# A change to a kernel

A Trainium2 kernel in Tile for eight cores. Each change is traced through the code before it is run; then its result is given, and at the end why.

## The inputs

From the reference program:

~~~python
D_MODEL = 1024
BATCH = 1
SEQ = 256
DEPTH = 2
SGU_CHUNK = 128
SGU_GROUPS = 4
SGU_WIDTH = 512
SGU_GROUP_W = SGU_WIDTH // SGU_GROUPS
SSM_WIDTH = 512
SSM_GROUP = 16
SSM_GROUPS = SSM_WIDTH // SSM_GROUP
SSM_STATE = 64
DT_MIN = 0.001
DT_MAX = 0.1
ATT_HEADS = 8
HEAD_DIM = 64
ATT_WIDTH = ATT_HEADS * HEAD_DIM
MOBA_BLOCK = 256
MOBA_TOPK = 3
Q_CHUNK = 128
N_BRANCH = 3
IN_COLS = 2 * SGU_WIDTH + SSM_WIDTH + 3 * ATT_WIDTH + N_BRANCH * D_MODEL
D_FF = -(-8 * D_MODEL // (3 * 256)) * 256
DN_ALPHA = (2 * DEPTH) ** 0.25
DN_BETA = (8 * DEPTH) ** -0.25
LN_EPS = 1e-5
NEG_INF = -1e30
kernel_name = "gated_hybrid_gmlp_s5_moba_deepnorm"
~~~

The reference program's inputs, by name, type and shape, before any split over the cores:

~~~text
x: bfloat16 [1, 256, 1024]
w_in: bfloat16 [2, 1024, 6144]
sgu_ln_g: bfloat16 [2, 512]
sgu_ln_b: bfloat16 [2, 512]
sgu_w: bfloat16 [2, 4, 128, 128]
sgu_b: bfloat16 [2, 4, 128]
ssm_lambda_re: bfloat16 [2, 32, 64]
ssm_lambda_im: bfloat16 [2, 32, 64]
ssm_log_dt: bfloat16 [2, 32]
ssm_b_re: bfloat16 [2, 32, 64, 16]
ssm_b_im: bfloat16 [2, 32, 64, 16]
ssm_c_re: bfloat16 [2, 32, 16, 64]
ssm_c_im: bfloat16 [2, 32, 16, 64]
ssm_d: bfloat16 [2, 512]
glu_w: bfloat16 [2, 512, 512]
glu_b: bfloat16 [2, 512]
w_branch_a: bfloat16 [2, 512, 1024]
w_branch_b: bfloat16 [2, 512, 1024]
w_branch_c: bfloat16 [2, 512, 1024]
w_out: bfloat16 [2, 1024, 1024]
ln1_g: bfloat16 [2, 1024]
ln1_b: bfloat16 [2, 1024]
ffn_w1: bfloat16 [2, 1024, 2816]
ffn_w3: bfloat16 [2, 1024, 2816]
ffn_w2: bfloat16 [2, 2816, 1024]
ln2_g: bfloat16 [2, 1024]
ln2_b: bfloat16 [2, 1024]
~~~

## The kernel

This version passes the check below. Parts that the changes do not touch are left out, as marked.

~~~python
import numpy as np
import ml_dtypes
from concourse import bass, mybir
BF = mybir.dt.bfloat16
F = mybir.dt.float32
ALU = mybir.AluOpType
AF = mybir.ActivationFunctionType
X = mybir.AxisListType.X
ALL = ("core_a", "core_b", "hbm")
ALPHA = 4.0 ** 0.25
EPS = 1e-5
MAGIC = 12582912.0
TWO_PI = 6.2831845
HID = (118, 117, 117)
# ... lines 15 to 23 left out
def _consts():
# ... lines 25 to 33 left out
    mult = np.concatenate([np.arange(5), 4.0 * np.arange(64)]).astype(np.float32)
    mult = np.broadcast_to(mult, (128, 69))
    cb = np.concatenate([ident, tril_t, 2 * ident, mult], 1).astype(ml_dtypes.bfloat16)
    return cb, al.astype(ml_dtypes.bfloat16)
def kernel(tc, ins, outs):
    nc = tc.nc
    out = outs[0]
    V, S, T, G, D = nc.vector, nc.scalar, nc.tensor, nc.gpsimd, nc.sync
    cb_np, al_np = _consts()
    cb_d, al_d = nc.inline_tensor(cb_np, name="cb_d"), nc.inline_tensor(al_np, name="al_d")
    pid = D.partition_id()
    with tc.sbuf_pool(name="sb", bufs=1) as P, tc.psum_pool(name="ps", bufs=1) as PP:
        cnt = [0]
        loc = [None]
        def sb(shape, dt=F, name="t", pool=None):
            cnt[0] += 1
            if pool is None and loc[0] is not None:
                loc[0] += 1
                return P.tile(shape, dt, name=f"{name}_{cnt[0]}", tag=f"loc{loc[0]}", bufs=1)
            return (pool or P).tile(shape, dt, name=f"{name}_{cnt[0]}")
# ... lines 54 to 61 left out
        def psf(shape):
            cnt[0] += 1
            return view(PP.tile([128, 512], F, name=f"pf_{cnt[0]}", tag="pf", bufs=5), shape)
# ... lines 65 to 67 left out
        def dma(eng, out, in_, slow=False):
            eng.dma_start(out=out, in_=in_, **({"allow_slow_non_contiguous": True} if slow else {}))
        W = [dict() for _ in range(2)]
# ... lines 71 to 76 left out
        def pieces(l, nm):
# ... lines 78 to 86 left out
            elif nm == "glu":
                yield t[:], ins["glu_w"][l].rearrange("(p s) n -> p s n", s=4)
            elif nm in ("wa", "wb", "wc"):
                yield t[:], ins["w_branch_" + nm[1]][l].rearrange("(p s) n -> p s n", s=4)
            elif nm == "out":
                yield t[:], ins["w_out"][l].rearrange("(p s) n -> p s n", s=8)
            elif nm in ("ffn_w1", "ffn_w3"):
                src = ins[nm][l].rearrange("(k p) n -> p k n", p=128)
                for k in (0, 4):
                    yield t[:, k:k + 4, :], src[:, k:k + 4, :]
            else:
                rows = ins["ffn_w2"][l].rearrange("(R m) n -> R (m n)", m=352)
# ... lines 99 to 101 left out
                yield t[117:118, :, 0, :], rows[:, 351 * 128:352 * 128].unsqueeze(0)
        def load(l, *names, dep=None):
            for nm in names:
                for dst, src in pieces(l, nm):
                    if dep is not None and dst.shape[0] > 1:
                        G.tensor_copy(dst[0:1, 0, 0:1], dep)
                    D.dma_start(out=dst, in_=src)
# ... lines 109 to 131 stand in the diff
        D.dma_start(out=sgw[:], in_=ins["sgu_w"].rearrange("l o t s -> t (l o) s"))
        sgb = sb([1, 2, 128], BF, "sgb")
        D.dma_start(out=sgb[:], in_=ins["sgu_b"].rearrange("l o t -> o l t"))
        sgn = sb([128, 2, 2, 64], BF, "sgn")
# ... lines 136 to 144 stand in the diff
        gown = sb([128, 2, 2], BF, "gown")
        lnw = sb([128, 3, 2, 128], BF, "lnw")
        for v, pre in enumerate(("ln1", "ln2")):
            dma(D, gown[:, v, :], ins[f"{pre}_g"][:, bass.ds(pid * 128, 128)].rearrange("l c -> c l"), True)
            for i, sfx in enumerate("gb"):
                o = (v * 2 + i) * 16
                D.dma_start(out=lnr[o:o + 16, :], in_=ins[f"{pre}_{sfx}"].rearrange("l (k p) -> (l k) p", p=128))
        fgb = W[0]["ffn_w1"][:].rearrange("p k n -> p (k n)")[:, 0:2048].rearrange("p (i n) -> p i n", i=2)
# ... lines 153 to 156 left out
        scr = sb([1, 1], F, "scr")
        S.activation(scr[:], ones[0:1, 0:1], AF.Exp)
        ones_f = sb([128, 128], F, "ones_f")
        G.memset(ones_f[:], 1.0)
        mhalf = sb([128, 2])
        G.memset(mhalf[:], -0.5)
        AB = sb([128, 4, 4, 2, 32], BF, "AB")
        QA = sb([128, 4, 5, 2, 32], BF, "QA")
        G.memset(AB[:], 0.0)
# ... lines 166 to 173 left out
        def warm(n, src=None):
            src = wtile[:] if src is None else src
            for _ in range(n):
                T.matmul(wps[:, 0:256], lhsT=wtile[0:src.shape[0], 0:128], rhs=src, start=True, stop=True)
# ... lines 178 to 184 left out
        def xcopy(h, k4, eng):
            (eng.copy if eng is S else eng.tensor_copy)(xT[:, k4 * 4:k4 * 4 + 4, h * 128:(h + 1) * 128], xpt[h, k4])
        dt, gb, ri = sb([128, 4]), sb([64, 2]), sb([128, 2, 4])
        x1, x2, x3 = sb([128, 4]), sb([128, 4]), sb([128, 4])
# ... lines 189 to 194 left out
        def prep_c():
# ... lines 196 to 204 left out
        def prep_common():
            bc5 = lambda a: a.unsqueeze(2).to_broadcast([128, 4, 5])
            m5 = mult[:, 0:5].unsqueeze(1).to_broadcast([128, 4, 5])
            S.activation(dt[:], ldb[:], AF.Exp)
            G.tensor_tensor(x3[:], lrb[:], dt[:], ALU.mult)
            G.tensor_tensor(rarg[:], bc5(x3[:]), m5, ALU.mult)
            S.activation(rn[:], rarg[:], AF.Exp)
            den, w1 = sb([128, 4]), sb([128, 4])
            L1, L2 = sb([128, 2, 4]), sb([128, 2, 4])
            V.tensor_tensor(den[:], lrb[:], lrb[:], ALU.mult)
            V.tensor_tensor(w1[:], lib[:], lib[:], ALU.mult)
            V.tensor_tensor(den[:], den[:], w1[:], ALU.add)
# ... lines 217 to 219 left out
            V.tensor_tensor(L2[:, 0], lib[:], den[:], ALU.mult)
            V.tensor_copy(L2[:, 1], L1[:, 0])
            V.scalar_tensor_tensor(x1[:], lib[:], 1.0 / (2 * np.pi), dt[:], ALU.mult, ALU.mult)
            V.tensor_scalar(x2[:], x1[:], MAGIC, MAGIC, ALU.add, ALU.subtract)
            V.tensor_tensor(x1[:], x1[:], x2[:], ALU.subtract)
            V.tensor_tensor(angs[:, 0], bc5(x1[:]), m5, ALU.mult)
            V.tensor_scalar(angs[:, 1], angs[:, 0], 0.25, None, ALU.add)
# ... lines 227 to 233 stand in the diff
            V.tensor_scalar(tr[:], ang[:], MAGIC, MAGIC, ALU.add, ALU.subtract)
            m, q, q2 = sb([128, 4]), sb([128, 2, 4]), sb([128, 2, 4])
            bc2 = lambda a: a.unsqueeze(1).to_broadcast([128, 2, 4])
            V.tensor_tensor(A[:, 0], rn[:], trs[:, 1], ALU.mult)
            V.tensor_tensor(A[:, 1], rn[:], trs[:, 0], ALU.mult)
            G.tensor_scalar(A[:, 2], A[:, 1], -1.0, None, ALU.mult)
            V.tensor_scalar(m[:], A[:, 0, :, 1], -1.0, None, ALU.add)
            V.tensor_tensor(q2[:], L2[:], bc2(A[:, 1, :, 1]), ALU.mult)
            V.tensor_tensor(q[:], L1[:], bc2(m[:]), ALU.mult)
            V.tensor_tensor(q[:], q[:], q2[:], ALU.add)
            u1, u2 = sb([128, 2, 4, 4]), sb([128, 2, 4, 4])
            qb = q[:].unsqueeze(3).to_broadcast([128, 2, 4, 4])
            for u, c in ((u1, 0), (u2, 1)):
                V.tensor_tensor(u[:], A[:, c, :, 0:4].unsqueeze(1).to_broadcast([128, 2, 4, 4]), qb, ALU.mult)
            V.tensor_tensor(wn[:, 0], u1[:, 0], u2[:, 1], ALU.subtract)
            V.tensor_tensor(wn[:, 1], u1[:, 1], u2[:, 0], ALU.add)
        def prep_tables():
            V.tensor_tensor(ang[:], ang[:], tr[:], ALU.subtract)
            S.activation(tr[:], ang[:], AF.Sin, scale=TWO_PI)
            G.tensor_copy(rt[:, :, :, 1:64], rn[:, :, 4:5].unsqueeze(2).to_broadcast([128, 4, 2, 63]))
        def cmul(E, xr, xi, yn, N, dst, conj_neg, l):
# ... lines 255 to 265 left out
        def prep_ab(E, l):
            cmul(E, Bt[0], Bt[1], wn, 4, AB, False, l)
        def prep_qa(E, l):
            cmul(E, Cc[:, 0], Cc[:, 1], A, 5, QA, True, l)
        def prep_pt(l):
            pt = psb([64, 8, 128])
            for n in range(4):
                for c in range(2):
                    for j in range(2):
                        T.transpose(pt[32 * j:32 * j + 32, 2 * n + c, :], AB[:, 2 * l + j, n, c, :], ident)
            (S.copy if l else V.tensor_copy)(PT[l][:], pt)
        def prep_kt(l):
            kp = psf([64, 4, 32])
            for j in range(2):
                for n in range(4):
                    for c in range(2):
                        T.matmul(kp[32 * j:32 * j + 32, n, :], lhsT=AB[:, 2 * l + j, n, c, :], rhs=QA[:, 2 * l + j, 0, c, :],
                                 start=c == 0, stop=c == 1)
            for j in range(2):
                b = slice(32 * j, 32 * j + 32)
                S.copy(KT[l][b, 1:4, b], kp[b, 1:4, :])
                V.scalar_tensor_tensor(KT[l][b, 0, b], ident[b, b], dcol[b, l:l + 1], kp[b, 0, :], ALU.mult, ALU.add)
        WT = []
        def prep_sgu():
            for l in range(2):
                pt = psb([128, 128])
                T.transpose(pt, sgw[:, l, :], ident)
                wt = sb([128, 128], BF, "sguT", pool=P)
                V.tensor_tensor(wt[:], pt, tril, ALU.mult)
                WT.append(wt)
        gb2 = sb([128, 2, 2, 8, 2], BF, "gb2")
        ghalf = sb([128, 2, 2])
        def prep_ln():
            pt = psb([128, 2, 2, 16])
            T.transpose(pt.rearrange("p a b c -> p (a b c)"), lnr[:], ident[0:64, 0:64])
# ... lines 301 to 307 stand in the diff
            n = t.shape[2]
            p = psf([2, n])
            for k in range(8):
                T.matmul(p, lhsT=gb2[:, v, l, k, :], rhs=t[:, k, :], start=k == 0, stop=k == 7)
            r = sb([2, n], BF, "cs", pool=P)
            S.copy(r[:], p)
            CS[lw, nm] = r
        E = []
        for l in range(2):
            e = {}
            if l:
                e = {nm: E[0][nm] for nm in ("h0", "h1", "h2", "mg", "x1", "y", "ba", "bb", "bc")}
            for nm in ("st_s", "st_1", "st_2"):
                e[nm] = sb([128, 8, 4], F, nm)
            for nm in ("y", "ba", "bb", "bc")[4 * l:]:
                e[nm] = sb([128, 4, 256], BF, "x" + nm)
            for nm in ("x2", "mg", "x1")[:3 - 2 * l]:
                e[nm] = sb([128, 8, 256], BF, "x" + nm)
            for i in range(3 * (1 - l)):
                e[f"h{i}"] = sb([HID[i], 8, 256], BF, f"h{i}")
            E.append(e)
        shared = list({id(t): t[:] for e in E for t in e.values()}.values())
        with tc.collective(replica_groups=[list(range(8))], shared_outs=shared, sems=26) as cc:
            sems = list(cc.sems)
            def send(dst, src, pat):
                s = sems.pop()
                kw = {"sizes": {"q": 16}} if "(q s)" in pat else {}
                inc = cc.remote_dma_broadcast_einops(dst, src, remote_sem=s, repeat=pat, **kw)
                return lambda: cc.wait_inc(s, inc, acquire=[dst])
            FULL, SPLIT = "R p f -> S p R f", "R (q s) f -> S (R q) s f"
# ... lines 338 to 346 left out
            def ln_diag(ex, rs, var):
# ... lines 348 to 350 left out
                S.activation(dg[:, 1], ident, AF.Copy, scale=rs[:, 1:2])
# ... lines 352 to 354 left out
            def ln_rows(ms, sd, dg):
                pbc = psf([128, 256])
                for h in range(2):
                    T.matmul(pbc[:, 128 * h:128 * h + 128], lhsT=ones_f[:], rhs=dg[:, h], start=True, stop=True)
                pr = psb([2, 2, 128])
                for h in range(2):
                    T.transpose(pr[:, h, :], ms[:, h, :], ident)
                rbc, rows = sb([128, 256], F, "rbc"), sb([2, 256], BF, "rows")
                S.copy(rbc[:], pbc)
                V.tensor_copy(rows[:], pr.rearrange("p a b -> p (a b)"))
                return rows, rbc
            def own_xn(tok, ex, rs):
                xn = sb([128, 2, 128], F, "xn")
                for h in range(2):
                    V.tensor_scalar(xn[:, h], tok[:, h], ex[:, h:h + 1], rs[:, h:h + 1], ALU.subtract, ALU.mult)
                return xn
# ... lines 371 to 387 stand in the diff
                rk = sb([128, 2, 128], BF, "rk")
                S.copy(rk[:], tok)
                return wx, ws, rk
            lnwa = sb([128, 3, 2, 128], BF, "lnwa")
            st = {}
            class Layer:
# ... lines 394 to 402 stand in the diff
                    if self.fold:
                        T.matmul(p, lhsT=CS[self.l, nm][:], rhs=st["rows"][:], start=False, stop=True)
                def sa_mm(self):
                    psa = self.psa = psf([128, 2, 128])
                    for h in range(2):
                        for k in range(8):
                            T.matmul(psa[:, h, :], lhsT=st["xT"][:, k, h * 128:(h + 1) * 128], rhs=self.w["sa"][:, k, :],
                                     start=k == 0 and (h == 0 or not self.fold), stop=k == 7 and not self.fold)
                    if self.fold:
                        for h in range(2):
                            T.matmul(psa[:, h, :], lhsT=st["rows"][:, h * 128:(h + 1) * 128], rhs=CS[self.l, "sa"][:],
                                     start=False, stop=h == 1)
                def z_evac(self):
                    zT = sb([64, 256], BF, "zT")
                    if self.fold:
                        V.tensor_tensor(zT[:], self.pzu[0:64, :], st["rbc"][0:64, :], ALU.mult)
                    else:
                        S.copy(zT[:], self.pzu[0:64, :])
                    self.zT, self.zv = zT, zT[:].rearrange("p (k t) -> p t k", t=4)
                def qk_evac(self):
                    qT, kT = self.qT, self.kT = sb([64, 256], BF, "qT"), sb([64, 256], BF, "kT")
                    if self.fold:
                        rbc = st["rbc"]
                        V.scalar_tensor_tensor(qT[:], self.pqk[0:64, :], 0.125, rbc[0:64, :], ALU.mult, ALU.mult)
                        V.tensor_tensor(kT[:], self.pqk[64:128, :], rbc[64:128, :], ALU.mult)
                    else:
                        S.activation(qT[:], self.pqk[0:64, :], AF.Copy, scale=0.125)
                        S.copy(kT[:], self.pqk[64:128, :])
                def u_evac(self):
                    uT = self.uT = sb([64, 256], F, "uT")
                    src = self.pzu[64:128, :]
                    if self.fold:
                        V.tensor_tensor(uT[:], src, st["rbc"][64:128, :], ALU.mult)
                        src = uT[:]
                    self.u_src = src
                def u_gelu(self):
                    S.activation(self.uT[:], self.u_src, AF.Gelu_apprx_tanh)
                def sv_gelu(self):
                    vg, sq, s4 = sb([128, 2, 64]), sb([128, 64], BF), sb([128, 4])
# ... lines 442 to 448 left out
                def v_evac(self):
                    vat = self.vat = sb([128, 2, 64], BF, "vat")
                    for h in range(2):
                        S.activation(vat[:, h], self.psa[:, h, 64:128], AF.Copy, scale=st["rs"][:, h:h + 1] if self.fold else 1.0)
                def ssm_in(self):
                    self.Sp = [psf([128, 2, 64]) for _ in range(2)]
                    for j in range(2):
                        b = slice(32 * j, 32 * j + 32)
                        for c in range(2):
                            for t in range(4):
                                T.matmul(self.Sp[j][:, c, :], lhsT=PT[self.l][b, (3 - t) * 2 + c, :], rhs=self.zv[b, t, :],
                                         start=t == 0, stop=t == 3)
                def ssm_mod(self):
# ... lines 462 to 471 left out
                def ssm_scan(self):
# ... lines 473 to 480 left out
                    V.tensor_tensor(H[:, :, 1], ma[:, :, 1], mb[:, :, 0], ALU.add)
                    self.H = H
                def y_intra(self):
                    yp = self.yp = psf([64, 4, 64])
                    for t2 in range(4):
                        for t in range(t2 + 1):
                            T.matmul(yp[:, t2, :], lhsT=KT[self.l][:, t2 - t, :], rhs=self.zv[:, t, :],
                                     start=t2 == 0 and t == 0, stop=False)
                def y_inter(self):
                    for c in range(2):
                        for t2 in range(4):
                            for j in range(2):
                                T.matmul(self.yp[32 * j:32 * j + 32, t2, 1:64], lhsT=QA[:, 2 * self.l + j, t2 + 1, c, :],
                                         rhs=self.H[:, j, c, 0:63], start=False, stop=t2 == 3 and c == 1)
                def y_out(self):
                    yT = self.yT = sb([64, 256], BF, "yT")
                    S.activation(yT[:].rearrange("p (k t) -> p t k", t=4), self.yp, AF.Gelu_apprx_tanh)
                    self.w_y = send(self.e["y"][:], yT[:], SPLIT)
                def glu(self):
                    self.w_y()
# ... lines 501 to 506 stand in the diff
                    self.wb = send(self.e["bb"][:], bbT[:], SPLIT)
# ... lines 508 to 521 stand in the diff
                        T.matmul(pm[:, h, :], lhsT=ones[0:1, :], rhs=sgb[:, l, :], start=False, stop=True)
                    V.tensor_tensor(baT[:], self.uT[:], pm.rearrange("p a b -> p (a b)"), ALU.mult)
                    self.wa = send(self.e["ba"][:], baT[:], SPLIT)
                def scores(self):
                    sc = self.sc = psf([128, 384])
                    for lo, n, h in ((0, 128, 0), (128, 256, 1)):
                        T.matmul(sc[:, lo:lo + n], lhsT=ident, rhs=al[:, lo:lo + n], start=True, stop=False)
                        T.matmul(sc[:, lo:lo + n], lhsT=self.qT[:, h * 128:(h + 1) * 128], rhs=self.kT[:, 0:n], start=False, stop=True)
                def amax(self):
                    nm = self.nm = sb([128, 2])
                    V.tensor_reduce(nm[:, 0:1], self.sc[:, 0:128], X, ALU.max, negate=True)
                    V.tensor_reduce(nm[:, 1:2], self.sc[:, 128:384], X, ALU.max, negate=True)
                def aexp(self):
                    pe, rsum = self.pe, self.rsum = sb([128, 384], BF, "pe"), sb([128, 2])
                    for h, sl in ((0, slice(0, 128)), (1, slice(128, 384))):
                        S.activation(pe[:, sl], self.sc[:, sl], AF.Exp, bias=self.nm[:, h:h + 1], accum_out=rsum[:, h:h + 1])
                def anorm(self):
                    rinv, pe = sb([128, 2]), self.pe
                    V.reciprocal(rinv[:], self.rsum[:])
                    for h, sl in ((0, slice(0, 128)), (1, slice(128, 384))):
                        V.tensor_scalar(pe[:, sl], pe[:, sl], rinv[:, h:h + 1], None, ALU.mult)
                def atrans(self):
# ... lines 544 to 551 stand in the diff
                    T.matmul(po[:, 1, :], lhsT=vat[:, 0, :], rhs=pT[:, 1, :], start=True, stop=False)
                    T.matmul(po[:, 1, :], lhsT=vat[:, 1, :], rhs=pT[:, 2, :], start=False, stop=True)
                    bcT = sb([64, 256], BF, "bcT")
                    S.copy(bcT[:], po.rearrange("p a b -> p (a b)"))
                    self.wc = send(self.e["bc"][:], bcT[:], SPLIT)
                def gate_mm(self, nm):
                    n = "g%d" % "abc".index(nm)
                    self.gp[nm] = self.proj(n)
                    self.corr(n, self.gp[nm])
                def gate_act(self, nm):
                    g = self.g[nm] = sb([128, 256], F, "gt")
                    if self.fold:
                        V.tensor_tensor(g[:], self.gp[nm], st["rbc"][:], ALU.mult)
                        S.activation(g[:], g[:], AF.Tanh, scale=0.5)
                    else:
                        S.activation(g[:], self.gp[nm], AF.Tanh, scale=0.5)
                    if nm == "b":
                        G.tensor_scalar(g[:], g[:], 0.5, 0.5, ALU.mult, ALU.add)
                def branch(self, nm):
                    getattr(self, "w" + nm)()
                    p = psf([128, 256])
                    for s in range(4):
                        T.matmul(p, lhsT=self.w["w" + nm][:, s, :], rhs=self.e["b" + nm][:, s, :], start=s == 0, stop=s == 3)
                    m = sb([128, 256], F, "m" + nm)
                    if nm == "b":
                        V.tensor_tensor(m[:], self.g[nm][:], p, ALU.mult)
                    else:
                        V.scalar_tensor_tensor(m[:], self.g[nm][:], 1.0, p, ALU.add, ALU.mult)
                    return m
                def w_out(self):
                    psT = psf([128, 256])
# ... lines 583 to 798 stand in the diff
                e = L.e
                for i in range(3):
                    L.wh[i]()
                    for h in range(2):
                        for k in range(8):
                            T.matmul(pf2[h], lhsT=e[f"h{i}"][:, k, h * 128:(h + 1) * 128], rhs=W[1]["w2"][0:HID[i], k, i, :],
                                     start=i == 0 and k == 0, stop=i == 2 and k == 7)
                r, s4, sq = sb([128, 2, 128], BF, "rl"), sb([128, 4]), sb([128, 128])
                for h in range(2):
                    V.scalar_tensor_tensor(r[:, h], pf2[h], rh[:, h:h + 1], L.x1r[:, h], ALU.mult, ALU.add, accum_out=s4[:, h:h + 1])
                    S.activation(sq[:], r[:, h], AF.Square, accum_out=s4[:, 2 + h:3 + h])
                w_s = send(e["st_2"][:], s4[:], FULL)
                w_x = send(e["x2"][:], r[:].rearrange("p a b -> p (a b)"), FULL)
                w_s()
                ex, rs, _ = moments(e["st_2"][:], 1024)
# ... lines 814 to 816 left out
                dst = [xs[:, h, :] for h in range(2)]
                src = [e["x2"][:, :, h * 128:(h + 1) * 128] for h in range(2)]
# ... lines 819 to 825 left out
~~~

## The check

Each version is built for the chip and then run in the instruction-level simulator with its race detector on. The run must end, and the outputs must be finite and agree with the reference within bounds. A version can fail by a data race, a semaphore race, a deadlock, NaN or inf, wrong values, a read of memory that it has not written, or a refusal by the build. The simulator fills memory that was never written with NaN and refuses most reads of bytes that still belong to an earlier tile. Tile gives a tile its slot at its first write; tiles of one tag take their slots in the order in which the code first writes them, while other ready work may be reordered; a deadlock over slots is found when the kernel is built.

## Change 1, to the kernel above

~~~diff
--- before.py
+++ after.py
@@ -109,23 +109,22 @@
         cb = sb([128, 453], BF, "cb")
         ident, tril, ident2, mult = cb[:, 0:128], cb[:, 128:256], cb[:, 256:384], cb[:, 384:453]
         xs = sb([128, 2, 1024], BF, "xs")
-        D.dma_start(out=xs[:, 0, :], in_=ins["x"][0, 0:128, :])
-        D.dma_start(out=cb[:], in_=cb_d[:, :])
-        D.dma_start(out=xs[:, 1, :], in_=ins["x"][0, 128:256, :])
         lrb, lib, ldb = (sb([128, 4], BF, n) for n in ("lr", "li", "ld"))
         for g in range(2):
             src = ins["ssm_log_dt"].rearrange("l (j g) -> g (l j)", g=2)[g:g + 1, :]
             dma(S, ldb[64 * g:64 * g + 64, :], src.to_broadcast([64, 4]), True)
         dma(D, lib[:], ins["ssm_lambda_im"].rearrange("l (j g) p -> (g p) (l j)", g=2), True)
         dma(D, lrb[:], ins["ssm_lambda_re"].rearrange("l (j g) p -> (g p) (l j)", g=2), True)
-        load(0, "zu", "sa")
+        D.dma_start(out=cb[:], in_=cb_d[:, :])
+        D.dma_start(out=xs[:, 0, :], in_=ins["x"][0, 0:128, :])
         Bt = [sb([128, 4, 16], BF, "Bt") for _ in range(2)]
+        Cn = sb([64, 2, 2, 64], BF, "Cn")
         for c, nm in enumerate(("ssm_b_re", "ssm_b_im")):
             D.dma_start(out=Bt[c][:], in_=ins[nm].rearrange("l (j g) p h -> (g p) (l j) h", g=2))
-        Cn = sb([64, 2, 2, 64], BF, "Cn")
         for c, nm in enumerate(("ssm_c_re", "ssm_c_im")):
-            D.dma_start(out=Cn[:, :, c, :], in_=ins[nm].rearrange("l g h p -> (g h) l p"))
-        load(0, "qk")
+            dma(S, Cn[:, :, c, :], ins[nm].rearrange("l g h p -> (g h) l p"))
+        D.dma_start(out=xs[:, 1, :], in_=ins["x"][0, 128:256, :])
+        load(0, "zu", "sa", "qk")
         al = sb([128, 384], BF, "al")
         D.dma_start(out=al[:], in_=al_d[bass.ds(pid, 1), :, :].rearrange("o p n -> (o p) n"))
         sgw = sb([128, 2, 128], BF, "sgw")
@@ -136,9 +135,9 @@
         for i, nm in enumerate(("sgu_ln_g", "sgu_ln_b")):
             D.dma_start(out=sgn[:, i, :, :], in_=ins[nm].rearrange("l c -> (l c)").unsqueeze(0).to_broadcast([128, 128]).rearrange("p (l c) -> p l c", l=2))
         dcol, gbcol = sb([64, 2], BF, "dcol"), sb([64, 2], BF, "gbcol")
-        dma(D, dcol[:], ins["ssm_d"].rearrange("l c -> c l"), True)
-        dma(D, gbcol[:], ins["glu_b"].rearrange("l c -> c l"), True)
-        load(0, "g0", "g2", "g1", "glu", "wc", "wa", "wb", "out")
+        dma(S, dcol[:], ins["ssm_d"].rearrange("l c -> c l"), True)
+        dma(S, gbcol[:], ins["glu_b"].rearrange("l c -> c l"), True)
+        load(0, "glu", "g0", "g2", "wa", "wc", "g1", "wb", "out")
         xo = sb([128, 2, 128], BF, "xo")
         D.dma_start(out=xo[:], in_=ins["x"][0, :, bass.ds(pid * 128, 128)].rearrange("(h p) n -> p h n", p=128))
         lnr = sb([64, 128], BF, "lnr")
@@ -227,7 +226,8 @@
             V.tensor_scalar(trs[:], angs[:], MAGIC, MAGIC, ALU.add, ALU.subtract)
             V.tensor_tensor(angs[:], angs[:], trs[:], ALU.subtract)
             S.activation(trs[:], angs[:], AF.Sin, scale=TWO_PI)
-            xcopy(1, 1, V)
+            xcopy(0, 0, V)
+            xcopy(0, 1, V)
             mb = mult[:, 5:69].unsqueeze(1).to_broadcast([128, 4, 64])
             V.tensor_tensor(ang[:, 0], x1[:].unsqueeze(2).to_broadcast([128, 4, 64]), mb, ALU.mult)
             V.tensor_scalar(ang[:, 1], ang[:, 0], 0.25, None, ALU.add)
@@ -301,7 +301,7 @@
             dst = gb2[:].rearrange("p v l k i -> p v (l k) i")
             S.activation(dst[:, :, :, 0], pt[:, :, 0, :], AF.Copy, scale=-1.0)
             S.copy(dst[:, :, :, 1], pt[:, :, 1, :])
-            G.tensor_copy(ghalf[:], gown[:])
+            G.tensor_scalar(ghalf[:], gown[:], 0.5, None, ALU.mult)
         CS = {}
         def colsums(l, v, lw, nm):
             t = W[lw][nm]
@@ -371,17 +371,22 @@
             def own_x(xn, n):
                 for i, op in ((0, ALU.mult), (1, ALU.add)):
                     G.tensor_tensor(xn[:], xn[:], lnwa[:, n, i].unsqueeze(1).to_broadcast([128, 2, 128]), op)
-            def tail(rT, v, wn_x, wn_st, l):
-                rg, sq, st = sb([128, 256], BF, "rg"), sb([128, 256], BF, "rsq"), sb([128, 4])
-                V.tensor_scalar(rg[:], rT[:], ghalf[:, v, l:l + 1], None, ALU.mult)
+            def tail(psT, rbc, v, wn_x, wn_st, l):
+                rT, rg, sq, s4 = sb([128, 256], BF, "rT"), sb([128, 256], BF, "rg"), sb([128, 256], BF, "rsq"), sb([128, 4])
+                if rbc is None:
+                    V.tensor_scalar(rg[:], psT, ghalf[:, v, l:l + 1], None, ALU.mult)
+                    S.activation(rT[:], psT, AF.Copy, scale=0.5)
+                else:
+                    V.scalar_tensor_tensor(rg[:], psT, ghalf[:, v, l:l + 1], rbc[:], ALU.mult, ALU.mult)
+                    V.scalar_tensor_tensor(rT[:], psT, 0.5, rbc[:], ALU.mult, ALU.mult)
+                wx = send(E[l][wn_x][:], rg[:], FULL)
                 V.tensor_tensor(sq[:], rT[:], rT[:], ALU.mult)
-                wx = send(E[l][wn_x][:], rg[:], FULL)
                 ps = psf([128, 4])
                 for i in range(4):
                     T.matmul(ps[:, i:i + 1], lhsT=(rT, sq)[i // 2][:, (i % 2) * 128:(i % 2) * 128 + 128], rhs=ones[:, 0:1],
                              start=True, stop=True)
-                V.tensor_copy(st[:], ps)
-                ws = send(E[l][wn_st][:], st[:], FULL)
+                V.tensor_copy(s4[:], ps)
+                ws = send(E[l][wn_st][:], s4[:], FULL)
                 tok = psb([128, 2, 128])
                 for h in range(2):
                     T.transpose(tok[:, h, :], rT[:, h * 128:(h + 1) * 128], ident)
@@ -394,9 +399,9 @@
                 def __init__(self, l):
                     self.l, self.w, self.e, self.fold = l, W[l], E[l], l > 0
                     self.g, self.gp = {}, {}
-                def proj(self, nm):
-                    p = psf([128, 256])
-                    for k in range(8):
+                def proj(self, nm, p=None, ks=range(8)):
+                    p = psf([128, 256]) if p is None else p
+                    for k in ks:
                         T.matmul(p, lhsT=self.w[nm][:, k, :], rhs=st["xT"][:, k, :], start=k == 0, stop=k == 7 and not self.fold)
                     return p
                 def corr(self, nm, p):
@@ -501,6 +506,9 @@
                     pgl = psf([64, 256])
                     for s in range(4):
                         T.matmul(pgl, lhsT=self.w["glu"][:, s, :], rhs=self.e["y"][:, s, :], start=s == 0, stop=s == 3)
+                    self.pgl = pgl
+                def glu_act(self):
+                    pgl = self.pgl
                     tg, bbT = sb([64, 256], F, "tg"), sb([64, 256], BF, "bbT")
                     S.activation(tg[:], pgl, AF.Tanh, bias=gb[:, self.l:self.l + 1], scale=0.5)
                     V.scalar_tensor_tensor(bbT[:], tg[:], 1.0, self.yT[:], ALU.add, ALU.mult)
@@ -508,14 +516,18 @@
                 def sgu_mom(self):
                     self.w_st()
                     self.smom = moments(self.e["st_s"][:], 512)
-                def sgu_mix(self):
+                def sgu_norm(self):
                     l = self.l
                     ex, rs, _ = self.smom
-                    vn, vb, baT = sb([128, 2, 64]), sb([128, 2, 64], BF, "vb"), sb([64, 256], BF, "baT")
+                    vn, vb = sb([128, 2, 64]), sb([128, 2, 64], BF, "vb")
                     for h in range(2):
                         V.tensor_scalar(vn[:, h, :], self.vg[:, h, :], ex[:, h:h + 1], rs[:, h:h + 1], ALU.subtract, ALU.mult)
                     V.tensor_tensor(vn[:], vn[:], sgn[:, 0, l].unsqueeze(1).to_broadcast([128, 2, 64]), ALU.mult)
                     V.tensor_tensor(vb[:], vn[:], sgn[:, 1, l].unsqueeze(1).to_broadcast([128, 2, 64]), ALU.add)
+                    self.vb = vb
+                def sgu_mix(self):
+                    l, vb = self.l, self.vb
+                    baT = sb([64, 256], BF, "baT")
                     pm = psf([64, 2, 128])
                     for h in range(2):
                         T.matmul(pm[:, h, :], lhsT=vb[:, h, :], rhs=WT[l][:], start=True, stop=False)
@@ -544,8 +556,10 @@
                     ptp = psb([128, 3, 128])
                     for i in range(3):
                         T.transpose(ptp[:, i, :], self.pe[:, i * 128:(i + 1) * 128], ident)
+                    self.ptp = ptp
+                def ptcopy(self):
                     self.pT = sb([128, 3, 128], BF, "pT")
-                    V.tensor_copy(self.pT[:], ptp)
+                    V.tensor_copy(self.pT[:], self.ptp)
                 def aval(self):
                     po, pT, vat = psf([64, 2, 128]), self.pT, self.vat
                     T.matmul(po[:, 0, :], lhsT=vat[:, 0, :], rhs=pT[:, 0, :], start=True, stop=True)
@@ -583,216 +597,234 @@
                     for h in range(2):
                         T.matmul(psT[:, h * 128:(h + 1) * 128], lhsT=st["xres"][:, h, :], rhs=ident2, start=h == 0, stop=False)
                     self.w_mg()
-                    if self.fold:
-                        load(1, "w2", dep=self.e["mg"][0:1, 7, 0:1])
                     for k in range(8):
                         T.matmul(psT, lhsT=self.w["out"][:, k, :], rhs=self.e["mg"][:, k, :], start=False, stop=k == 7)
-                    r1 = sb([128, 256], BF, "r1")
-                    V.tensor_scalar(r1[:], psT, 0.5, None, ALU.mult)
-                    self.w_x1, self.w_s1, self.rk1 = tail(r1, 0, "x1", "st_1", self.l)
-                def merge(self, filler):
+                    self.w_x1, self.w_s1, self.rk1 = tail(psT, None, 0, "x1", "st_1", self.l)
+                def merge_ac(self):
                     m_a = self.branch("a")
-                    m_c = self.branch("c")
-                    V.tensor_tensor(m_c[:], m_c[:], m_a[:], ALU.add)
-                    filler()
+                    self.m_c = self.branch("c")
+                    V.tensor_tensor(self.m_c[:], self.m_c[:], m_a[:], ALU.add)
+                def merge_b(self):
                     m_b = self.branch("b")
                     mg = sb([128, 256], BF, "mg")
-                    V.tensor_tensor(mg[:], m_c[:], m_b[:], ALU.add)
+                    V.tensor_tensor(mg[:], self.m_c[:], m_b[:], ALU.add)
                     self.w_mg = send(self.e["mg"][:], mg[:], SPLIT)
                 def ffn_mm(self, nm, i):
                     p = psf([HID[i], 256])
                     for k in range(8):
                         T.matmul(p, lhsT=self.w[nm][:, k, i:352:3], rhs=self.e["x1"][:, k, :], start=k == 0, stop=False)
                     return p
-                def ffn_corr(self, i, p1, p3):
-                    for nm, p in (("ffn_w1", p1), ("ffn_w3", p3)):
-                        T.matmul(p, lhsT=CS[self.l, nm][:, i:352:3], rhs=self.rows1[:], start=False, stop=True)
-                def ffn_act(self, i, p1, p3):
+                def ffn_corr(self, nm, i, p):
+                    T.matmul(p, lhsT=CS[self.l, nm][:, i:352:3], rhs=self.rows1[:], start=False, stop=True)
+                def ffn_c(self, i, p1):
                     m = HID[i]
-                    a1, t, c, hh = sb([m, 256], F, "fa"), sb([m, 256], BF, "ft"), sb([m, 256], F, "fc"), sb([m, 256], BF, "fh")
+                    a1, t, c = sb([m, 256], F, "fa"), sb([m, 256], BF, "ft"), sb([m, 256], F, "fc")
                     V.tensor_tensor(a1[:], p1, self.rbc1[0:m, :], ALU.mult)
                     S.activation(t[:], a1[:], AF.Tanh, scale=0.5)
+                    return a1, t, c
+                def ffn_c2(self, atc):
+                    a1, t, c = atc
                     V.scalar_tensor_tensor(c[:], t[:], 1.0, a1[:], ALU.add, ALU.mult)
+                    return c
+                def ffn_h(self, i, c, p3):
+                    hh = sb([HID[i], 256], BF, "fh")
                     V.tensor_tensor(hh[:], c[:], p3, ALU.mult)
                     self.wh.append(send(self.e[f"h{i}"][:], hh[:], FULL))
-                def ffn_up(self):
+                def ffn_up(self, loads):
                     self.wh = []
+                    w1, w3 = "ffn_w1", "ffn_w3"
                     self.w_x1()
-                    p10 = self.ffn_mm("ffn_w1", 0)
+                    p10 = self.ffn_mm(w1, 0)
                     self.w_s1()
                     self.st1 = moments(self.e["st_1"][:], 1024)
-                    if not self.fold:
-                        load(1, "zu", "sa", "qk", dep=self.e["x1"][0:1, 7, 0:1])
+                    loads()
                     ms, self.sd1, dg = ln_diag(*self.st1)
-                    p30 = self.ffn_mm("ffn_w3", 0)
+                    p30 = self.ffn_mm(w3, 0)
                     self.rows1, self.rbc1 = ln_rows(ms, self.sd1, dg)
-                    p11 = self.ffn_mm("ffn_w1", 1)
-                    self.ffn_corr(0, p10, p30)
-                    self.ffn_act(0, p10, p30)
+                    p11 = self.ffn_mm(w1, 1)
+                    self.ffn_corr(w1, 0, p10)
+                    self.ffn_corr(w3, 0, p30)
+                    self.ffn_corr(w1, 1, p11)
+                    x0 = self.ffn_c(0, p10)
+                    x1 = self.ffn_c(1, p11)
+                    c0 = self.ffn_c2(x0)
+                    self.ffn_h(0, c0, p30)
+                    c1 = self.ffn_c2(x1)
+                    p31 = self.ffn_mm(w3, 1)
+                    self.ffn_corr(w3, 1, p31)
+                    p12 = self.ffn_mm(w1, 2)
+                    self.ffn_corr(w1, 2, p12)
+                    self.ffn_h(1, c1, p31)
+                    x2 = self.ffn_c(2, p12)
+                    c2 = self.ffn_c2(x2)
+                    p32 = self.ffn_mm(w3, 2)
+                    self.ffn_corr(w3, 2, p32)
+                    self.ffn_h(2, c2, p32)
                     xn = own_xn(self.rk1, *self.st1[0:2])
-                    p31 = self.ffn_mm("ffn_w3", 1)
-                    self.ffn_corr(1, p11, p31)
-                    self.ffn_act(1, p11, p31)
                     own_x(xn, self.l)
                     self.x1r = xn
-                    p12 = self.ffn_mm("ffn_w1", 2)
-                    p32 = self.ffn_mm("ffn_w3", 2)
-                    self.ffn_corr(2, p12, p32)
-                    self.ffn_act(2, p12, p32)
             with tc.manual_schedule():
                 loc[0] = None
                 L = Layer(0)
                 xres = sb([128, 2, 128], BF, "xres")
                 st["xT"], st["xres"] = xT, xres
-                warm(20)
+                warm(16)
                 xtrans(0, 0)
                 xtrans(0, 1)
-                xcopy(0, 0, V)
-                xcopy(0, 1, V)
+                prep_common()
+                prep_c()
                 xtrans(1, 0)
+                xcopy(1, 0, S)
                 xtrans(1, 1)
-                xcopy(1, 0, S)
-                prep_common()
+                xcopy(1, 1, S)
+                prep_ab(V, 0)
+                prep_qa(G, 0)
                 loc[0] = 0
                 L.pzu = L.proj("zu")
-                prep_ab(V, 0)
                 L.z_evac()
                 L.u_evac()
+                prep_pt(0)
+                prep_tables()
                 L.sa_mm()
-                prep_c()
-                prep_qa(G, 0)
+                L.ssm_in()
                 L.pqk = L.proj("qk")
-                prep_tables()
-                prep_pt(0)
+                L.qk_evac()
+                L.ssm_mod()
                 L.sv_gelu()
+                load(0, "ffn_w1", dep=L.s4[0:1, 0:1])
+                prep_kt(0)
                 L.u_gelu()
-                L.v_evac()
-                L.qk_evac()
-                L.ssm_in()
                 L.scores()
-                L.ssm_mod()
-                L.amax()
                 L.ssm_scan()
-                prep_sgu()
-                L.aexp()
-                L.gate_mm("a")
-                prep_kt(0)
                 L.y_intra()
                 L.y_inter()
                 L.y_out()
+                L.v_evac()
+                L.amax()
+                L.aexp()
+                prep_sgu()
+                L.sgu_mom()
+                L.gate_mm("a")
+                G.tensor_scalar(gb[:], gbcol[:], 0.5, None, ALU.mult)
+                L.glu()
+                L.glu_act()
+                load(0, "ffn_w3", dep=L.e["y"][0:1, 3, 0:1])
                 L.anorm()
-                L.sgu_mom()
                 L.atrans()
+                L.sgu_norm()
                 L.sgu_mix()
+                L.ptcopy()
                 L.aval()
                 L.gate_act("a")
                 L.gate_mm("c")
                 L.gate_act("c")
                 L.gate_mm("b")
                 L.gate_act("b")
-                G.tensor_scalar(gb[:], gbcol[:], 0.5, None, ALU.mult)
-                L.glu()
-                load(0, "ffn_w1", dep=L.yT[0:1, 0:1])
                 G.tensor_scalar(xres[:], xo[:], ALPHA, None, ALU.mult)
+                L.merge_ac()
+                L.merge_b()
                 prep_ln()
-                load(0, "ffn_w3", dep=L.e["y"][0:1, 3, 0:1])
-                def fill():
-                    colsums(0, 0, 0, "ffn_w1")
-                L.merge(fill)
-                load(0, "w2", dep=L.e["bb"][0:1, 3, 0:1])
+                colsums(0, 0, 0, "ffn_w1")
                 prep_ab(V, 1)
-                colsums(0, 0, 0, "ffn_w3")
                 L.w_out()
                 for n, (pre, l) in enumerate((("ln1", 0), ("ln1", 1), ("ln2", 0))):
                     for i, sfx in enumerate("gb"):
                         D.dma_start(out=lnw[:, n, i, :], in_=ins[f"{pre}_{sfx}"][l:l + 1, bass.ds(pid * 128, 128)].to_broadcast([128, 128]))
                 prep_qa(V, 1)
-                warm(8)
+                colsums(0, 0, 0, "ffn_w3")
                 prep_pt(1)
-                prep_kt(1)
+                warm(4)
+                def loads():
+                    load(0, "w2", dep=L.e["x1"][0:1, 7, 0:1])
+                    load(1, "zu", "sa", dep=L.e["x1"][0:1, 7, 0:1])
+                L.ffn_up(loads)
                 V.tensor_scalar(lnwa[:].rearrange("p a b c -> p (a b c)"), lnw[:].rearrange("p a b c -> p (a b c)"), ALPHA, None, ALU.mult)
-                L.ffn_up()
                 xsd = sb([128, 2, 128], BF, "xsd")
                 for h in range(2):
                     V.tensor_scalar(xsd[:, h], L.x1r[:, h], L.sd1[:, h:h + 1], None, ALU.mult)
+                prep_kt(1)
                 psT = psf([128, 256])
-                for h in range(2):
-                    T.matmul(psT[:, h * 128:(h + 1) * 128], lhsT=xsd[:, h, :], rhs=ident2, start=h == 0, stop=False)
                 for i in range(3):
                     L.wh[i]()
                     for k in range(8):
                         T.matmul(psT, lhsT=W[0]["w2"][0:HID[i], k, i, :], rhs=L.e[f"h{i}"][:, k, :],
-                                 start=False, stop=i == 2 and k == 7)
-                load(1, "g0", dep=L.e["h2"][0:1, 7, 0:1])
-                r2 = sb([128, 256], BF, "r2")
-                V.scalar_tensor_tensor(r2[:], psT, 0.5, L.rbc1[:], ALU.mult, ALU.mult)
-                w_x2, w_s2, rk2 = tail(r2, 1, "x2", "st_2", 0)
-                for nm in ("zu", "qk", "sa"):
+                                 start=i == 0 and k == 0, stop=i == 2 and k == 7)
+                    if i == 0:
+                        for h in range(2):
+                            T.matmul(psT[:, h * 128:(h + 1) * 128], lhsT=xsd[:, h, :], rhs=ident2, start=False, stop=False)
+                load(1, "qk", dep=L.e["h2"][0:1, 7, 0:1])
+                w_x2, w_s2, rk2 = tail(psT, L.rbc1, 1, "x2", "st_2", 0)
+                for nm in ("zu", "sa", "qk"):
                     colsums(0, 1, 1, nm)
-                warm(4)
+                warm(2)
                 e0 = L.e
                 loc[0] = None
                 w_x2()
                 w_s2()
-                load(1, "glu", "wc", "wa", "wb", "g2", dep=e0["x2"][0:1, 7, 0:1])
-                for i, sfx in enumerate("gb"):
-                    D.dma_start(out=fgb[:, i, :], in_=ins[f"ln2_{sfx}"][1:2, :].to_broadcast([128, 1024]))
+                load(1, "glu", "g0", "g2", "wa", "wc", "g1", "wb", "out", dep=e0["x2"][0:1, 7, 0:1])
                 L = Layer(1)
                 st["xT"] = e0["x2"]
                 L.pzu = L.proj("zu")
                 st_in = moments(e0["st_2"][:], 1024)
                 st["rs"] = st_in[1]
                 ms, sd, dg = ln_diag(*st_in)
-                L.pqk = L.proj("qk")
                 st["rows"], st["rbc"] = ln_rows(ms, sd, dg)
-                x2n = own_xn(rk2, *st_in[0:2])
                 loc[0] = 0
                 L.corr("zu", L.pzu)
                 L.z_evac()
+                L.pqk = L.proj("qk", None, range(0, 4))
+                L.ssm_in()
+                L.proj("qk", L.pqk, range(4, 8))
                 L.corr("qk", L.pqk)
                 L.qk_evac()
+                L.ssm_mod()
                 L.sa_mm()
-                L.u_evac()
-                L.ssm_in()
                 L.scores()
                 L.sv_gelu()
-                load(1, "g1", "out", dep=L.s4[0:1, 0:1])
+                load(1, "ffn_w1", "ffn_w3", dep=L.s4[0:1, 0:1])
+                L.amax()
+                L.ssm_scan()
+                L.aexp()
+                colsums(0, 1, 1, "g0")
+                L.gate_mm("a")
+                colsums(0, 1, 1, "g2")
+                L.y_intra()
+                L.y_inter()
+                L.y_out()
+                L.u_evac()
+                L.sgu_mom()
+                L.u_gelu()
+                L.v_evac()
+                L.anorm()
+                L.gate_act("a")
+                L.atrans()
+                L.sgu_norm()
+                L.ptcopy()
+                L.gate_mm("c")
+                L.aval()
+                L.sgu_mix()
+                L.glu()
+                L.glu_act()
+                L.gate_act("c")
+                colsums(0, 1, 1, "g1")
+                L.gate_mm("b")
+                L.gate_act("b")
+                x2n = own_xn(rk2, *st_in[0:2])
                 own_x(x2n, 2)
                 st["xres"] = xres2 = sb([128, 2, 128], BF, "xres", pool=P)
                 G.tensor_copy(xres2[:], x2n[:])
-                L.u_gelu()
-                L.v_evac()
-                L.ssm_mod()
-                L.amax()
-                L.aexp()
-                L.ssm_scan()
-                colsums(0, 1, 1, "g0")
-                L.gate_mm("a")
-                L.y_intra()
-                L.y_inter()
-                L.y_out()
-                L.anorm()
-                L.sgu_mom()
-                L.atrans()
-                colsums(0, 1, 1, "g2")
-                L.sgu_mix()
-                L.aval()
-                L.gate_act("a")
-                L.gate_mm("c")
-                L.gate_act("c")
-                L.glu()
-                load(1, "ffn_w1", dep=L.e["y"][0:1, 3, 0:1])
-                colsums(0, 1, 1, "g1")
-                L.gate_mm("b")
-                L.gate_act("b")
-                def fill():
-                    colsums(1, 0, 1, "ffn_w1")
-                L.merge(fill)
-                load(1, "ffn_w3", dep=L.e["bb"][0:1, 3, 0:1])
+                L.merge_ac()
+                L.merge_b()
+                colsums(1, 0, 1, "ffn_w1")
+                warm(2)
                 L.w_out()
+                colsums(1, 0, 1, "ffn_w3")
                 warm(4)
-                colsums(1, 0, 1, "ffn_w3")
-                L.ffn_up()
+                def loads():
+                    load(1, "w2", dep=L.e["x1"][0:1, 7, 0:1])
+                    for i, sfx in enumerate("gb"):
+                        D.dma_start(out=fgb[:, i, :], in_=ins[f"ln2_{sfx}"][1:2, :].to_broadcast([128, 1024]))
+                L.ffn_up(loads)
                 rh = sb([128, 2], F, "rh")
                 V.tensor_scalar(rh[:], L.st1[1][:], 0.5, None, ALU.mult)
                 pf2 = [psf([128, 128]), psf([128, 128])]
~~~

### Trace

1. The diff, hunk by hunk.
- Loads: `xs`, `cb`, `Cn` and the weight loads are reordered, and `Cn`, `dcol` and `gbcol` move to the ScalarE queue.
- `prep_common`: `xcopy(1, 1, V)` becomes `xcopy(0, 0, V)` and `xcopy(0, 1, V)`.
- `ghalf` now holds 0.5 × `gown`.
- `tail` takes `psT` and `rbc`, and makes `rg` and `rT` itself.
- `proj` takes a tile and a k range.
- `glu`, `sgu_mix` and `atrans` are each split in two.
- `merge` is split, `w_out` loses its `w2` load, and the FFN helpers are split.
- `ffn_up` takes a `loads` callback and moves `own_xn`/`own_x` to its end.
- The schedule of both layers is rewritten: `pf` slots, `loc` tags, load deps, the place of the `lnwa` scaling, and of `x2n`.

2. Load hunk. `dma(S, Cn[:, :, c, :], ...)` leaves `slow` False, and the old D copy passed no flag either. The last dim `p` is contiguous on both sides, so the move needs no flag. `cb` is still loaded before `prep_common` reads `mult`.

3. Transposes. `xtrans(0, 0)` and `xtrans(0, 1)` come first, then `prep_common` copies both out on V, and `xtrans(1, 0)` and `xtrans(1, 1)` follow with S copies. Each `xpt[h, k4]` is written before its copy, and all four are copied before `L.proj("zu")`. The lines of `xtrans` and `prep_c` are left out, so their PSUM tags are not counted.

4. `tail`. Old: r = 0.5·psT and rg = r·g. New: rg = psT·ghalf with ghalf = 0.5·g, times `rbc` in the second use. `rT` is 0.5·psT, times `rbc` there. The values agree. `scalar_tensor_tensor` has one PSUM tensor, `psT`, and one SBUF tensor, `rbc`, within the Trainium skill's limit of one PSUM tensor input on VectorE. V and S both read the bank of `psT`; Tile orders pairs of engines on one bank of a tensor.

5. Does the split `proj("qk", None, range(0, 4))` keep its sum? k=0 has start, k=1..3 add, `ssm_in` writes other full-bank tiles, k=4..7 add, and `corr` stops. The other groups' `first_mm` clears only their own banks, by the Trainium skill's PSUM page. The sum survives.

6. FFN down in layer 0: i=0, k=0 starts over all 256 columns; k=1..7 add; then the two `xsd` halves add with start=False onto set bits; i=1 and i=2 add, and k=7 of i=2 stops. That is the same sum in another order.

7. `pf` slots, five. Layer 0: pzu, psa, Sp0, Sp1 and pqk make five. `qk_evac` frees pqk, so kp has a slot, and after kp's reads `sc` takes one, even if both Sp tiles live until the scan. pzu lives until `u_gelu`. Layer 1: pzu, Sp0, Sp1, psa and sc are five at most after pqk goes. `ffn_up`: p10, p30, pbc and p11 are four; p10 goes at `ffn_c`, p30 at `ffn_h(0)`, before p31. With slots from a free pool this fits; the exact choice of slot is not printed.

8. `loc` tags: does a layer 0 tile live into layer 1? `rk2` does, to `own_xn(rk2, ...)`, now after `gate_act("b")`. Its index comes after all of layer 0's merge, `w_out` and FFN allocations, which layer 1 has not yet repeated at that point. No slot is asked for early.

9. Semaphores: per layer there is one send each for st_s, y, bb, ba, bc, mg, x1, st_1, x2 and st_2, plus three for h: 13. Two layers make 26, the size of `cc.sems`. Shared `x1`: Pool reads it for the `w2` and `zu` deps; those loads lead to the x2 and later sends before a peer can send x1 again. That closes.

10. Weights and corrections. `load(0, "ffn_w1", dep=L.s4[0:1, 0:1])` follows `sv_gelu`; `load(0, "w2")` is inside `loads`, before the down matmuls. `CS` for g0, g2 and g1 is computed before each `corr`. `gb` is written before `glu_act`.

11. Moved reads in `ffn_up`. The last lines are `own_x(xn, self.l)` and `self.x1r = xn`. `own_x` runs `G.tensor_tensor(xn[:], xn[:], lnwa[:, n, i].unsqueeze(1)...)` for i = 0 and 1. Who writes `lnwa` before it? The tile is made by `lnwa = sb([128, 3, 2, 128], BF, "lnwa")`, and the only write printed is `V.tensor_scalar(lnwa[:]..., lnw[:]..., ALPHA, None, ALU.mult)`.

12. Old order: that V line, then `L.ffn_up()`. New order: `L.ffn_up(loads)` first, then the V line. Run layer 0, n = 0: i = 0 multiplies `xn` by `lnwa[:, 0, 0]`, and i = 1 adds `lnwa[:, 0, 1]`. Both are traced before `lnwa` has any write. Tile builds dependencies from earlier accesses, so the later write becomes a write after the read and cannot be moved before it. Could other code have written it, say `prep_ln`? Its printed lines write `gb2` and `ghalf`; the left-out lines have no reason shown to fill `lnwa`, and `lnw` itself is loaded only just before, after `L.w_out()`.

13. Consequence: a tile gets its slot at its first write, so the read names a tile with no bytes of its own yet; at best the bytes are never-written SBUF, NaN in the simulator. It would go into `x1r`, then `xsd`, then `psT`. It is met on every schedule, at the first `own_x`. Layer 1's `own_x(x2n, 2)` comes after the write and would be sound.

14. Weighing. The sums, slots, semaphores and load order close. The one certain fault is the read of `lnwa` in layer 0 before its only write. It is met as an unwritten read, before NaN could spread to an output. The forecast is a read of memory that was never written.

Verdict before the run: it reads memory that it has not written, or goes out of bounds (chance of passing: 3 in 100).

### Result

The version read memory that it had not written, or went out of bounds.

~~~text
concourse.bass_interp.WorkerFailure: Worker process crashed during simulation: 1 (exit code 1), 2 (exit code 1), 3 (exit code 1), 4 (exit code 1), 5 (exit code 1), 6 (exit code 1), 7 (exit code 1), 8 (exit code 1)
Worker 1 raised RuntimeError: Attempt to read data for sbuf tensor lnwa_102_259 (id: 106) accessed memory that's uninitialized
(The other workers' errors are in this exception's `raised`, and on stderr.)
~~~

## Trying a fix

Step 11 found this fault: the tile in the message, `lnwa_102_259`, is the `lnwa` that layer 0's `own_x` reads. The repair must supply the scaled weights before layer 0's `own_x`; returning only the scaling line ahead of `L.ffn_up(loads)` leaves the late `own_x` and the new FFN order intact.

~~~diff
--- before.py
+++ after.py
@@ -738,6 +738,6 @@
                     load(0, "w2", dep=L.e["x1"][0:1, 7, 0:1])
                     load(1, "zu", "sa", dep=L.e["x1"][0:1, 7, 0:1])
+                V.tensor_scalar(lnwa[:].rearrange("p a b c -> p (a b c)"), lnw[:].rearrange("p a b c -> p (a b c)"), ALPHA, None, ALU.mult)
                 L.ffn_up(loads)
-                V.tensor_scalar(lnwa[:].rearrange("p a b c -> p (a b c)"), lnw[:].rearrange("p a b c -> p (a b c)"), ALPHA, None, ALU.mult)
                 xsd = sb([128, 2, 128], BF, "xsd")
                 for h in range(2):
~~~

The scaling then writes all of `lnwa` before either `own_x`, and its source `lnw` is filled by the six DMAs issued after `L.w_out()`. VectorE may wait for those DMAs, but they precede the callback's loads and depend on nothing from `ffn_up`. No tile, slot or send is added. The remaining risk is a fault hidden behind the crash, such as a race on the shared buffers or an unchecked `loc` tag in layer 1. Chance of passing: 77 in 100.

The patched version passed the check.

The pass confirms the place of the scaling line and the order that the rest of change 1 keeps, for the check only, as the patched version was not run on a chip. The patch cures the fault and gives up only that line's move behind the FFN. The forecast's "before either `own_x`" miscounts: `own_x` is called three times, once in each layer's `ffn_up` and once on `x2n`, all after the write.

## Why change 1 failed

The rule is that a read depends only on writes traced before it: Tile builds its dependencies from the accesses in that order, so a later write waits for the read and cannot supply it. Before the change, the V line stood just ahead of `L.ffn_up()`, so the first `own_x` waited for the scaled values.

A chip would likely compute wrong values too, though this was not run there: by the code, `own_x` would multiply and add whatever SBUF held, and the result goes through `x1r` and `xsd` into `psT`.

The trace in hindsight. Steps 11 to 13 decided it, and they hold: they found the single printed write, compared the old and new order, and followed the read to `own_x` with n = 0. Recounted: 13 sends per layer (the one for `st_s` stands in left-out lines) make the 26 of `sems=26`. The `pf` tiles peak at five in layer 0 and at no more than five in layer 1, where the last reads of the `Sp` tiles are left out, so `bufs=5` is enough. Step 12 rested partly on a guess about left-out lines ("have no reason shown to fill `lnwa`"); the message settles that nothing filled the bytes read. Steps 3 and 8 leaned on left-out lines or an unprinted allocation total. The patched version keeps the rest of this order, so the doubts on slots, semaphores and the split `qk` sum are settled for the check, not for a chip.

To carry over. When a change moves the line that fills a tile past a call, read the callee's body, including its last lines, for a read of that tile, and do so for the first layer, where no earlier write can stand in.
